# A change to a kernel

A Trainium2 kernel in raw Bass. Each change is traced through the code before it is run; then its result is given, and at the end why.

## The inputs

From the reference program:

~~~python
D_MODEL = 1024
BATCH = 1
SEQ = 256
DEPTH = 2
HEAD_DIM = 64
RET_HEADS = 4
FOX_HEADS = 4
RWKV_HEADS = 4
RET_W = RET_HEADS * HEAD_DIM
FOX_W = FOX_HEADS * HEAD_DIM
RWKV_W = RWKV_HEADS * HEAD_DIM
RET_CHUNK = 128
FOX_BLOCK = 128
ROPE_BASE = 10000.0
DECAY_LORA = 64
AAA_LORA = 64
GATE_LORA = 128
N_BRANCH = 3
D_FF = -(-(8 * D_MODEL) // (3 * 256)) * 256
NORM_EPS = 1e-6
RET_GN_EPS = 1e-5
RWKV_GN_EPS = 64e-5
RET_COLS = 4 * RET_W
FOX_COLS = 3 * FOX_W + FOX_HEADS
RWKV_COLS = 3 * RWKV_W + DECAY_LORA + AAA_LORA + GATE_LORA
GATE_COLS = N_BRANCH * D_MODEL
IN_COLS = RET_COLS + FOX_COLS + RWKV_COLS + GATE_COLS
GRID_W = 64
NQ_A = 4
NKV_A = 2
NQ_B = 4
NKV_B = 2
NH_C = 4
NQ_D = 4
NKV_D = 2
DIFF_DIM = HEAD_DIM // 2
BRANCH_W = 4 * HEAD_DIM
D_MIX = 4 * BRANCH_W
D_IN = (2 * NQ_A + 2 * NKV_A) * HEAD_DIM + (2 * NQ_B + 2 * NKV_B) * HEAD_DIM + 4 * NH_C * HEAD_DIM + (2 * NQ_D + 2 * NKV_D) * 2 * DIFF_DIM
Q_BLOCK = 128
WINDOW = 128
NA_KH = 8
NA_KW = 16
EPS = 1e-6
def setup_inputs(seed=0):
    out = dict(first_inputs(seed))
    for name, value in second_inputs(seed + 1).items():
        if name != "x":
            out[name + "_2"] = value
    return out
def setup_inputs(seed=0):
    import zlib
    import numpy as np
    out = dict(_drawn_inputs(seed))
    spreads = {}
    factors = {'ret_gn': 5.982,
     'fox_q_norm': 8.0,
     'fox_k_norm': 8.0,
     'rwkv_k_k': 8.0,
     'rwkv_k_a': 5.208,
     'rwkv_gn': 5.814,
     'norm_g_2': 6.055,
     'qn_a_2': 8.0,
     'kn_a_2': 8.0,
     'sink_b_2': 8.0,
     'rpb_c_2': 8.0,
     'lam_k1_2': 2.983,
     'lam_q2_2': 6.989,
     'lam_k2_2': 8.0,
     'subln_d_2': 8.0,
     'final_g_2': 2.783}
    for name, (base, spread) in spreads.items():
        noise = np.random.default_rng([zlib.crc32(name.encode()), seed]).standard_normal(out[name].shape)
        drawn = base * np.exp(spread * noise) if base else spread * noise
        out[name] = __import__('jax').numpy.asarray(drawn.astype(out[name].dtype))
    for name, factor in factors.items():
        out[name] = (out[name] * factor).astype(out[name].dtype)
    return out
~~~

## The kernel

This version passes the check below. Parts that the changes do not touch are left out, as marked.

~~~python
from contextlib import ExitStack
import numpy as np
import concourse.bass as bass
from concourse import mybir
F32 = mybir.dt.float32
F32R = mybir.dt.float32r
ALU = mybir.AluOpType
ACT = mybir.ActivationFunctionType
AX = mybir.AxisListType
P = 128
D = 1024
KT = D // P
# ... lines 13 to 24 left out
RING = 6
# ... lines 26 to 127 left out
        self.sem = ctx.enter_context(nc.semaphore(name)) if isinstance(name, str) else name
        self.per, self.step, self.credit = per, step, credit
    def after(self, layer, k):
        return self.sem, layer * (self.per * self.step) + (k + self.credit) * self.step
# ... lines 132 to 134 left out
def build(nc, x_in, w_in, w_fox, lora_w, p_all, w_out, w_gate_up, w_down, cols, vec1, mu, w_in2, w_out2,
          vec2, rpb, tables, out):
    with ExitStack() as ctx:
        def sb(name, shape):
            return ctx.enter_context(nc.sbuf_tensor(name, shape, F32))
        def sig(name, per, step=1, credit=0):
            return Signal(ctx, nc, name, per, step, credit)
# ... lines 142 to 148 left out
        ring = sb("ring", [P, RING, 2048])
# ... lines 150 to 195 left out
        in_high = [nc.alloc_sbuf_tensor_at(f"in_high{i}", [P, KT, 256], F32R, offset=ring_at + 8192 * (4 + i)) for i in range(2)]
        in_third = nc.alloc_sbuf_tensor_at("in_third", [P, KT, 256], F32R, offset=scratch_at + 4 * 2560)
        high2 = [(*in_high, in_third), (in_high[0], in_third, in_high[1])]
        in_low = [nc.alloc_sbuf_tensor_at(f"in_low{i}", [P, KT, 256], F32R, offset=ring_at + 8192 * i) for i in range(4)]
        wo_high = [nc.alloc_sbuf_tensor_at(f"out_high{q}", [P, 2, D], F32R, offset=o)
                   for q, o in enumerate((scratch_at + 4 * 12288, scratch_at, scratch_at + 4 * 7168, yT_at))]
        wo_low = [nc.alloc_sbuf_tensor_at(f"out_low{q}", [P, 2, D], F32R, offset=ring_at + 8192 * SLOT1[26 + q]) for q in range(4)]
        mT_high = nc.alloc_sbuf_tensor_at("merged_high", [P, KT, S], F32R, offset=scratch_at + 4 * 5120)
        mT_low = nc.alloc_sbuf_tensor_at("merged_low", [P, KT, S], F32R, offset=scratch_at + 4 * 2048)
        x_low = nc.alloc_sbuf_tensor_at("x_low", [P, KT, S], F32R, offset=x_at)
        x_kept = nc.dram_tensor("x_kept", (P, KT, S), F32, kind="Internal").ap()
        h_low = nc.alloc_sbuf_tensor_at("h_low", [P, KT, S], F32R, offset=scratch_at)
        ff_e = scratch[:, 6144:7168].rearrange("p (b c) -> p b c", b=2)
        ff_t = scratch[:, 7168:8192].rearrange("p (b c) -> p b c", b=2)
        a_split = [split(f"act_split{b}", scratch_at + 4 * at_, 512) for b, at_ in enumerate((8192, 10752))]
        def passes(a, b):
            return (a[0], b[0]), (a[0], b[1]), (a[1], b[0])
        sumsq = small[:, 2:4]
        rstd_x = small[:, 4:6]
        st = small[:, 16:512]
        consts_in = sig("consts_in", 0, 16)
        shift_in = sig("shift_table_in", 0, 16)
        late_in = sig("late_tables_in", 0, 16)
        x_in_s = sig("x_first_half_in", 0, 16)
        vec_in = sig("vec_in", 1, 16)
        vec2_in = sig("vec2_in", 1, 16)
        zeroed = sig("zeroed", 0)
        fox_g = sig("fox_gains", 1)
        lora_in = sig("lora_in", 3, 16)
        mu_in = sig("mu_in", 1, 16)
        wf_in = sig("wf_in", 1, 16)
        U1, U2 = [FFN_BASE[s] + (FF_IT + 1 - s // 3) // 2 for s in range(RING)], [SLOT2.count(s) for s in range(RING)]
        ring_in = [sig(f"ring_in{s}", U1[s], 16) for s in range(RING)]
        ring_in2 = [Signal(ctx, nc, ring_in[s].sem, U2[s], 16, credit=DEPTH * U1[s]) for s in range(RING)]
        def goes_on(first, per):
            return Signal(ctx, nc, first.sem, per, first.step, credit=DEPTH * first.per)
        class Norm:
            def __init__(self):
                self.high, self.low, self.sq = (sig(f"norm_{n}", 4) for n in ("high", "low", "squares"))
                self.folded, self.summed, self.sums, self.root, self.diag, self.spread, self.spread_out = \
                    (sig(f"norm_{n}", 1) for n in ("folded", "summed", "sums", "root", "diag", "spread", "spread_out"))
        norms = Norm()
        in_hi = sig("in_high_done", 23)
        in_hi2 = goes_on(in_hi, G2)
        in_lo = sig("in_low_done", 23)
        in_lo2 = goes_on(in_lo, G2)
        x_saved = sig("x_saved", 1, 16)
        x_back = sig("x_back", 1, 16)
        x_saved2, x_back2 = goes_on(x_saved, 1), goes_on(x_back, 1)
        first_in = sig("first_tables_in", 0, 16)
        x_in_b = sig("x_second_half_in", 0, 16)
        first_hi, first_lo = sig("first_halves_high", 0), sig("first_halves_low", 0)
        first_half_in = sig("first_half_in", 0, 16)
        second_half_in = sig("second_half_in", 0, 16)
        gains_in = sig("gains_in", 0, 16)
        g_full = sig("g_full", 23)
        g_out = sig("g_out", 23)
        f_gain = sig("f_weights_scaled", 1)
        f_full = sig("f_full", 1)
        f_part = sig("f_part", 1)
        f_parted = sig("f_parted", 1)
        f_out = sig("f_out", 1)
        ret_rot = sig("ret_rot", 1)
        ret_tp = sig("ret_tp", 2)
        ret_qk = sig("ret_qk", 2)
        ret_sc = sig("ret_sc", 4)
        ret_st = sig("ret_st", 4)
        ret_y = sig("ret_y", 1)
        ret_var = sig("ret_var", 1)
        ret_rstd = sig("ret_rstd", 1)
        ret_eg = sig("ret_eg", 1)
        y_ready = sig("y_ready", 2)
        y_tp = sig("y_tp", 2)
        y_T = sig("y_T", 3)
        fox_x = sig("fox_x", 1)
        fox_sp = sig("fox_sp", 1)
        fox_ss = sig("fox_ss", 1)
        fox_rstd = sig("fox_rstd", 1)
        fox_lf = sig("fox_lf", 1)
        fox_c = sig("fox_c", 1)
        fox_aug = sig("fox_aug", 1)
        fox_tp = sig("fox_tp", 4)
        fox_qk = sig("fox_qk", 4)
        class Att:
            def __init__(self, tag, items, branches, first=None):
                self.sc = goes_on(first.sc, items) if first else sig(f"{tag}_scored", items)
                self.mx = goes_on(first.mx, items) if first else sig(f"{tag}_maxed", items)
                self.ex = goes_on(first.ex, items) if first else sig(f"{tag}_exped", items)
                self.tp = goes_on(first.tp, 4 * branches) if first else sig(f"{tag}_ptrans", 4 * branches)
                self.pt = goes_on(first.pt, 4 * branches) if first else sig(f"{tag}_pcopied", 4 * branches)
                self.y = goes_on(first.y, branches) if first else sig(f"{tag}_y", branches)
                self.nm = goes_on(first.nm, 12) if first else sig(f"{tag}_normed", 4)
        fox = Att("fox", 4, 1)
        att = Att("att", 20, 4, fox)
        mixd = sig("diff_mixed", 4)
        rw_lo = sig("rw_low_done", 2)
        shift_ok = sig("shift_table", 0)
# ... lines 293 to 459 left out
        def head_pairs(r, first, heads):
            return [r[:, t, first + 2 * i:first + 2 * i + 2, :] for i in range(heads // 2) for t in range(NT)]
# ... lines 462 to 465 left out
        def _(sp):
# ... lines 467 to 475 left out
            for l in range(DEPTH):
                ll = slice(l, l + 1)
                for n in range(len(IN_STARTS)):
                    free = [g_full.after(l, n - 3)] if n >= 4 else [ffn_before(l, n)] if l else []
                    if l == 0 and n == 0:
                        half = slice(0, 1024)
                        load([first_half_in], [], 0, ring[:, 0, half], tile(w_in[ll, 0])[:, half])
                        half = slice(1024, 2048)
                        load(ring_in, [], 0, ring[:, 0, half], tile(w_in[ll, 0])[:, half])
                        sp.dma_start(fresh[:, 4:8], x_in[:, 4:8]).then_inc(x_in_b.sem, 16)
                    elif l == 0 and n == 1:
                        half = slice(0, 1024)
                        load([second_half_in], [], 0, ring[:, 1, half], tile(w_in[ll, 1])[:, half])
                        half = slice(1024, 2048)
                        load(ring_in, [], 1, ring[:, 1, half], tile(w_in[ll, 1])[:, half])
                    else:
                        load(ring_in, free, SLOT1[n], ring[:, SLOT1[n], :], tile(w_in[ll, n]))
# ... lines 493 to 500 left out
                for i, b in enumerate(BRANCHES):
                    s = SLOT1[23 + i]
                    load(ring_in, [g_full.after(l, 20 + i)], s, ring[:, s, :], tile(p_all[ll, b]))
                for q, free in ((0, g_full.after(l, 22)), (1, g_full.after(l, 23)), (3, g_full.after(l, 23)), (2, mg.after(l, 4))):
                    s = SLOT1[26 + q]
                    load(ring_in, [free], s, ring[:, s, :], tile(w_out[ll, q]))
                def ffn_loads(it, half, free):
                    b = 3 * half
                    load(ring_in, [free[0]], b, ring[:, b, :], block_tile(w_gate_up, ll, it, 0))
                    load(ring_in, [free[1]], b + 1, ring[:, b + 1, :], block_tile(w_gate_up, ll, it, 1))
                    load(ring_in, [free[2]], b + 2, ring[:, b + 2, :], block_tile(w_down, ll, it, 0))
# ... lines 512 to 519 left out
            for l in range(DEPTH):
                ll = slice(l, l + 1)
                for n in range(G2):
# ... lines 523 to 526 left out
                    load(ring_in2, free, SLOT2[n], ring[:, SLOT2[n], :], tile(w_in2[ll, n]))
# ... lines 528 to 532 left out
                for q, n in enumerate((10, 11, 12, 12)):
                    s = SLOT2[G2 + q]
                    load(ring_in2, [b_full.after(l, n)], s, ring[:, s, :], tile(w_out2[ll, q]))
# ... lines 536 to 540 left out
        def _(pe):
# ... lines 542 to 546 left out
                        last = mm(bank[4][:, t * 4:t * 4 + 4], squares[:, c, t * P:(t + 1) * P], tab["ones"][:, 0:4],
                                  start=c == 0, stop=c == 1)
                last.then_inc(norms.summed.sem, 1)
            def spread_roots(e):
                pe.wait_ge(*norms.diag.after(SPREADS.index(e), 1))
                for t in range(NT):
                    last = mm(bank[5][:, t * P:(t + 1) * P], tab["ones"], diag[:, t, :], start=True, stop=True)
                last.then_inc(norms.spread.sem, 1)
            def spread_last():
                pe.wait_ge(*norms.root.after(FINAL, 1))
                for b, done in ((5, norms.spread), (7, spread_two)):
                    for t in range(NT):
                        last = mm(bank[b][:, t * P:(t + 1) * P], rstd_x[:, t:t + 1].broadcast_to([P, P]), ident, start=True, stop=True)
                    last.then_inc(done.sem, 1)
            def split_operands(n, l=None):
                return (in_high[n % 2] if l is None else high2[l][n % 3]), in_low[n % 4]
            def token_major(w, out, t):
                for k in range(KT):
                    h = [v[:, k, t * P:(t + 1) * P] for v in (h_high, x_low)]
                    for i, (a, b) in enumerate(passes(h, [v[:, k, :] for v in w])):
                        last = mm(out, a, b, start=k == 0 and i == 0, stop=k == KT - 1 and i == 2)
                return last
            def half_pair(n, t, e, l=None, blocks=range(4)):
                w = [v[:].rearrange("p k n -> p (k n)").rearrange("p (k n) -> p k n", k=4) for v in split_operands(n, l)]
                for k in blocks:
                    c = n % 2 * 4 + k
                    if e is not None and n < 2 and t == 0 and k % 2 == 0:
                        pe.wait_ge(*norms.low.after(e, c // 2 + 1))
                    h = [v[:, c, t * P:(t + 1) * P] for v in (h_high, x_low)]
                    for i, (a, b) in enumerate(passes(h, [v[:, k, :] for v in w])):
                        last = mm(bank[(n - n % 2 + t) % 4][:], a, b, start=c == 0 and i == 0, stop=c == KT - 1 and i == 2)
                return last
            def warm_up(count):
                pe.wait_ge(zeroed.sem, 2)
                both = mix_high[3][:].rearrange("p k s -> p (k s)")
                for _ in range(count):
                    mm(bank[7][:], both[:, 0:P], both, start=True, stop=True)
            def begin(n):
                w_high, w_low = (v[:].rearrange("p k n -> p (k n)").rearrange("p (k n) -> p k n", k=4) for v in split_operands(n))
                def part(h, w, k):
                    for t in range(NT):
                        last = mm(bank[t][:], h[:, 4 * n + k, t * P:(t + 1) * P], w[:, k, :],
                                  start=n == 0 and k == 0 and w is w_high and h is h_high, stop=n == 1 and k == 3 and w is w_low)
                    return last
                for half in range(2):
                    pe.wait_ge(*norms.high.after(0, 2 * n + half + 1))
                    pe.wait_ge(*(first_hi.after(0, n + 1) if half == 0 else in_hi.after(0, n + 1)))
                    for k in (2 * half, 2 * half + 1):
                        part(h_high, w_high, k)
                for half in range(2):
                    pe.wait_ge(*norms.low.after(0, 2 * n + half + 1))
                    for k in (2 * half, 2 * half + 1):
                        part(x_low, w_high, k)
                for half in range(2):
                    pe.wait_ge(*(first_lo.after(0, n + 1) if half == 0 else in_lo.after(0, n + 1)))
                    for k in (2 * half, 2 * half + 1):
                        last = part(h_high, w_low, k)
                last.then_inc(g_full.sem, 1)
            def group(l, g):
                pe.wait_ge(*in_lo.after(l, g + 1))
                if g >= 4 and g % 2 == 0:
                    pe.wait_ge(*g_out.after(l, g - 2))
                for t in range(NT):
                    if g < PAIRED1:
                        last = half_pair(g, t, 2 * l)
                    else:
                        last = token_major(split_operands(g), bank[g % 4][:, t * 256:(t + 1) * 256], t)
                last.then_inc(g_full.sem, 1)
            def fill(l, first, end):
                for n in range(first, end):
                    g, half, k2 = 11 + n // 4, n // 2 % 2, n % 2
                    if n % 4 == 0:
                        pe.wait_ge(*in_lo.after(l, g + 1))
                        pe.wait_ge(*g_out.after(l, 10 if g == 12 else g - 3))
                    for k in range(4 * k2, 4 * k2 + 4):
                        w = [v[:, k, half * P:(half + 1) * P] for v in split_operands(g)]
                        for i, (a, b) in enumerate(passes(w, (h_high[:, k, :], x_low[:, k, :]))):
                            last = mm(bank[g % 4][:, half * 256:(half + 1) * 256], a, b,
                                      start=k == 0 and i == 0, stop=k == KT - 1 and i == 2)
                    if n % 4 == 3:
                        last.then_inc(g_full.sem, 1)
            def forget_cols(l):
                pe.wait_ge(*f_gain.after(l, 1))
                for half in range(2):
                    for q in range(4):
                        k = 4 * half + q
                        last = mm(bank[6][32 * q:32 * q + 32, 0:S], w_f32[:, k, :], fresh[:, k, :], start=half == 0, stop=half == 1)
                last.then_inc(f_part.sem, 1)
            def forget_sums(l):
                pe.wait_ge(*f_parted.after(l, 1))
                for t in range(NT):
                    last = mm(bank[6][:, t * NH:(t + 1) * NH], f_parts[:, t * P:(t + 1) * P], tab["part"], start=True, stop=True)
                last.then_inc(f_full.sem, 1)
# ... lines 640 to 935 left out
            def merge(l, i, blocks=range(4)):
# ... lines 937 to 940 left out
                w = ring[:, s, :].rearrange("p (k n) -> p k n", k=2)
# ... lines 942 to 971 left out
            def ffn(l):
                e = 2 * l + 1
                def gate_up(it, half, first=False):
                    for part in range(2):
                        pe.wait_ge(*w_lo[part].after(l, it + 1))
                        w = [w_split[part][:, e, :].rearrange("p (k n) -> p k n", k=KT) for e in range(2)]
                        for f in range(2):
                            for k in range(KT):
                                if first and part == 0 and f == 0 and k % 2 == 0:
                                    pe.wait_ge(*norms.low.after(e, k // 2 + 1))
                                h = (h_high[:, k, :], h_low[:, k, :])
                                for i, (a, b) in enumerate(passes([v[:, k, f * P:(f + 1) * P] for v in w], h)):
                                    last = mm(bank[2 * half + part][:, f * S:(f + 1) * S], a, b,
                                              start=k == 0 and i == 0, stop=k == KT - 1 and i == 2)
                            if first and part == 1 and f == 0:
                                spread_roots(e)
                        last.then_inc(ff_gu.sem, 1)
                        if first and part == 0:
                            sum_squares(e)
                def down(it, half, end=False, pair=2, first=False):
                    pe.wait_ge(*ff_act.after(l, it + 1))
                    pe.wait_ge(*w_lo[2].after(l, it + 1))
                    w = [w_split[pair][:, e, :].rearrange("p (k n) -> p k n", k=2) for e in range(2)]
                    for m in range(KT):
                        for k in range(2):
                            act_ = [a_split[half][:, e, k * S:(k + 1) * S] for e in range(2)]
                            for i, (a, b) in enumerate(passes([v[:, k, m * P:(m + 1) * P] for v in w], act_)):
                                last = mm(bank[4 + m // 2][:, m % 2 * S:(m % 2 + 1) * S], a, b,
                                          start=first and m % 2 == 0 and k == 0 and i == 0,
                                          stop=end and m % 2 == 1 and k == 1 and i == 2)
                        if end and m % 2:
                            last.then_inc(ff_end.sem, 1)
                    if not end:
                        last.then_inc(ff_dn.sem, 1)
                gate_up(0, 0, True)
                gate_up(1, 1)
                pe.wait_ge(*norms.spread_out.after(e, 1))
                down(0, 0, first=True)
                gate_up(2, 0)
                down(1, 1)
                with pe.Fori(0, FF_IT // 2 - 1) as j:
                    gate_up(j * 2 + 3, 1)
                    down(j * 2 + 2, 0)
# ... lines 1015 to 1021 stand in the diff
                    begin(1)
                    pe.wait_ge(first_in.sem, 16)
                    pe.wait_ge(zeroed.sem, 3)
                    sum_squares(0)
                else:
                    group(l, 0)
                    sum_squares(2 * l)
                    group(l, 1)
                forget_cols(l)
                group(l, 2)
                forget_sums(l)
                spread_roots(2 * l)
                group(l, 3)
                group(l, 4)
                rw_difference(l)
                group(l, 5)
                group(l, 6)
                rw_lora_transposes(l)
                group(l, 7)
                rw_lora_products(l)
                group(l, 8)
                rw_decay_sums(l)
                group(l, 9)
                ret_transposes(l)
                group(l, 10)
                ret_scores(l)
                fill(l, 0, 2)
                ret_out(l)
                fox_cumsum(l)
                fill(l, 2, 4)
                fox_transposes(l)
                fill(l, 4, 6)
                scores, weigh, values = attention(
                    l, fox, 0, 0, [(f_qk[0:HD + 2, 0, h, :], f_qk[0:HD + 2, 1, h, :]) for h in range(NH)], 1,
                    lambda kt, h: rf[:, kt, FOX0 + 2 * W4 + h * HD:FOX0 + 2 * W4 + (h + 1) * HD], causal=True)
                pe.wait_ge(*fox_qk.after(l, 4))
                scores(0, 1)
                fill(l, 6, 9)
                weigh(0)
                scores(2, 3)
                weigh(1)
                fill(l, 9, 11)
                values(0)
# ... lines 1065 to 1237 left out
        def _(act):
            f = nc.scalar.activation
            def norm(e, source, save=None):
                for j in range(4):
# ... lines 1242 to 1244 left out
                    for k in (2 * j, 2 * j + 1):
                        last = f(h_high[:, k, :], source[:, k, :], ACT.Copy, scale=gain[:, e, k:k + 1])
# ... lines 1247 to 1250 left out
            def sums(e):
                act.wait_ge(*norms.summed.after(e, 1))
                f(sumsq, bank[4][:, 0:8].rearrange("p (t c) -> p t c", t=NT)[:, :, 0], ACT.Copy).then_inc(norms.sums.sem, 1)
            def scaled(to, source, scale):
                for t in range(NT):
                    last = f(to[:, t], source[:, t], ACT.Copy, scale=scale[:, t:t + 1])
                return last
            def in_split2(l, n):
                act.wait_ge(*ring_in2[n % 4].after(l, n // 4 + 1))
                f(high2[l][n % 3][:], ring[:, n % 4, :].rearrange("p (k n) -> p k n", k=KT), ACT.Copy).then_inc(in_hi2.sem, 1)
            def in_split(l, n, slots, done):
                act.wait_ge(*slots[n % 4].after(l, n // 4 + 1))
                f(in_high[n % 2][:], ring[:, n % 4, :].rearrange("p (k n) -> p k n", k=KT), ACT.Copy).then_inc(done.sem, 1)
# ... lines 1264 to 1266 left out
            def out_high(l, q, half=None):
# ... lines 1268 to 1270 left out
                f(wo_high[q][:, c, :], ring[:, s, :].rearrange("p (k n) -> p k n", k=2)[:, c, :], ACT.Copy).then_inc(wo_hi.sem, 1)
            def merged_high(l, f2):
                act.wait_ge(*mg_out.after(l, 9 + f2))
                f(mT_high[:, 2 * f2:2 * f2 + 2, :], mT[:, 2 * f2:2 * f2 + 2, :], ACT.Copy).then_inc(mt_hi.sem, 1)
            def group(l, g, split=True):
                act.wait_ge(*g_full.after(l, g + 1))
                if g < 11:
                    in_split(l, g + 2, ring_in, in_hi)
# ... lines 1279 to 1283 left out
                if g < PAIRED1:
                    if g % 2:
                        to = rw[:, :, (g - 1) * 256:(g + 1) * 256] if g < 4 else rf[:, :, (g - 5) * 256:(g - 3) * 256]
                        for t in range(NT):
                            last = f(to[:, t], bank[(g - 1 + t) % 4][:], ACT.Copy, scale=rstd_x[:, t:t + 1])
                            if g < 4:
                                c = slice((g - 1) * 256, (g + 1) * 256)
                                last = f(rw_high[:, t, c], bank[(g - 1 + t) % 4][:], ACT.Copy, scale=rstd_x[:, t:t + 1])
# ... lines 1292 to 1294 left out
                else:
                    m = 2 * GATE_ORDER[g - 11]
                    f(gate[:, m:m + 2, :], b, ACT.Copy).then_inc(g_out.sem, 1)
                if 11 <= g < 21 and split:
                    in_split(l, g + 2, ring_in, in_hi)
                if g == 22:
                    fetch_x(l, x_saved, x_back)
            def gate_tanh(l, i):
                act.wait_ge(*gt_n.after(l, 2 * i + 2))
                g_ = gate[:, 16 - 8 * i:24 - 8 * i, :]
                f(g_, g_, ACT.Tanh, scale=0.5).then_inc(gt.sem, 1)
            def y_copy(l, b, tp_s, to, from_bank, done, scale=1.0):
                act.wait_ge(*tp_s.after(l, b + 1))
                f(to, from_bank[:].rearrange("p (c s) -> p c s", c=2), ACT.Copy, scale=scale).then_inc(done.sem, 1)
            def attention(l, a, i0, b0, comps, source, causal=False, sink=False):
                def exps(n):
                    act.wait_ge(*a.mx.after(l, i0 + n + 1))
                    if n >= 2:
                        if comps == 1:
                            act.wait_ge(*a.tp.after(l, b0 + n - 1))
                        else:
                            act.wait_ge(*mixd.after(l, n // 2))
                    for t in range(NT):
                        i = (i0 + n) * 2 + t
                        c = seen(t, causal)
                        last = f(a_p[:, n % 2, c], source(n)[:, c], ACT.Exp,
                                 bias=nmax[:, i:i + 1], accum_out=psum_[:, i:i + 1])
                    if sink:
                        last = f(st[:, 204 + 2 * n:206 + 2 * n], nmax[:, (i0 + n) * 2:(i0 + n) * 2 + 2], ACT.Exp, bias=v2("sink")[:, n:n + 1])
                    last.then_inc(a.ex.sem, 1)
                def copy(h):
                    act.wait_ge(*a.tp.after(l, b0 + h + 1))
                    w = seen(1, causal).stop
                    f(a_pt[:, h % 2, 0:w], bank[6][:, 0:w], ACT.Copy).then_inc(a.pt.sem, 1)
                return exps, copy
            act.dma_start(gain[:], cols).then_inc(gains_in.sem, 16)
            act.dma_start(table[:, 0:N_FIRST], tables[:, 0:N_FIRST]).then_inc(first_in.sem, 16)
            act.wait_ge(zeroed.sem, 1)
            f(small[:, 10:11], zeros[:, 0:1].bitcast(F32), ACT.Copy)
            act.wait_ge(gains_in.sem, 16)
            def first_high(j):
                act.wait_ge((x_in_s, x_in_b)[j // 2].sem, 16)
                for k in (2 * j, 2 * j + 1):
                    last = f(h_high[:, k, :], fresh[:, k, :], ACT.Copy, scale=gain[:, 0, k:k + 1])
                last.then_inc(norms.high.sem, 1)
# ... lines 1340 to 1347 stand in the diff
            first_high(3)
            second = ring[:, 1, :].rearrange("p (k n) -> p k n", k=KT)
            act.wait_ge(second_half_in.sem, 16)
            f(in_high[1][:, 0:4, :], second[:, 0:4, :], ACT.Copy).then_inc(first_hi.sem, 1)
            act.wait_ge(*ring_in[1].after(0, 1))
            f(in_high[1][:, 4:8, :], second[:, 4:8, :], ACT.Copy).then_inc(in_hi.sem, 1)
            for j in range(4):
                f(squares[:, 2 * j:2 * j + 2, :], fresh[:, 2 * j:2 * j + 2, :], ACT.Square).then_inc(norms.sq.sem, 1)
            act.dma_start(x_kept, fresh).then_inc(x_saved.sem, 16)
            for l in range(DEPTH):
                group(l, 0)
                group(l, 1)
                act.wait_ge(*f_part.after(l, 1))
                f(f_parts, bank[6][:, 0:S], ACT.Copy).then_inc(f_parted.sem, 1)
                group(l, 2)
                act.wait_ge(*f_full.after(l, 1))
                scaled(fx, bank[6][:, 0:2 * NH].rearrange("p (t h) -> p t h", t=NT), rstd_x).then_inc(f_out.sem, 1)
                for g in range(3, 5):
                    group(l, g)
                act.wait_ge(*rs_u.after(l, 1))
                f(rows4(lo)[:, :, 0:HD], rw[:, :, 3 * W4:3 * W4 + HD], ACT.Tanh)
                f(rows4(lo)[:, :, HD:2 * HD], rw[:, :, 3 * W4 + HD:3 * W4 + 2 * HD], ACT.Copy)
                f(rows4(lo)[:, :, 2 * HD:W4], rw[:, :, 3 * W4 + 2 * HD:4 * W4], ACT.Tanh, scale=0.5).then_inc(rl_e.sem, 1)
                group(l, 5)
                group(l, 6)
                act.wait_ge(*rl_tp.after(l, 1))
                for i in range(2):
                    last = f(w_lT[:, i, :], bank[4 + i][:, 0:S], ACT.Copy)
                last.then_inc(rl_T.sem, 1)
                group(l, 7)
                act.wait_ge(*rl_z.after(l, 2))
                f(w_lw_a, w_lw_a, ACT.Tanh, scale=0.5).then_inc(rl_ez.sem, 1)
                act.wait_ge(*rl_mm.after(l, 3))
                f(w_g, bank[4][:], ACT.Copy).then_inc(rl_g.sem, 1)
                group(l, 8)
                act.wait_ge(*rw_cum.after(l, 1))
                act.wait_ge(*rw_cx.after(l, 1))
                f(w_ep, bank[5][:], ACT.Exp)
                f(w_em, bank[5][:], ACT.Exp, scale=-1.0)
                f(w_ex, w_t1, ACT.Exp).then_inc(rw_ex.sem, 1)
                act.wait_ge(*rw_fs.after(l, 1))
                f(w_f3[:, 0:16], bank[6][:, 0:16], ACT.Copy).then_inc(rw_fc.sem, 1)
                act.wait_ge(*rw_fd.after(l, 1))
                f(w_fe, w_fe, ACT.Exp).then_inc(rw_fe.sem, 1)
                group(l, 9)
                for a in range(2):
                    act.wait_ge(*ret_tp.after(l, a + 1))
                    f(r_qkT[:, a], bank[(4, 7)[a]][:].rearrange("p (i s) -> p i s", i=2), ACT.Copy, scale=0.125 if a else 1.0)\
                        .then_inc(ret_qk.sem, 1)
                act.wait_ge(*fox_x.after(l, 1))
# ... lines 1398 to 1404 left out
                for a in range(2):
                    for t in range(NT):
                        act.wait_ge(*fox_tp.after(l, 2 * a + t + 1))
                        f(f_qk[0:HD + 2, a, :, t * P:(t + 1) * P],
                          bank[4 + 2 * a + t][0:HD + 2, :].rearrange("p (h s) -> p h s", h=NH), ACT.Copy)\
# ... lines 1410 to 1422 left out
                f(yT[:, 1], bank[7][:].rearrange("p (c s) -> p c s", c=2), ACT.Copy, scale=0.5).then_inc(y_T.sem, 1)
                y_copy(l, 0, y_tp, yT[:, 0], bank[6], y_T, 0.25)
                for t in range(NT):
                    for i, to in enumerate((m_art, m_bk)):
                        act.wait_ge(*rt_tp.after(l, 2 * t + i + 1))
                        f(to[t], bank[4 + 2 * t + i][:].rearrange("p (a b s) -> p a b s", a=2, b=2), ACT.Copy).then_inc(rt_T.sem, 1)
                def matrices_copied(t):
                    act.wait_ge(*rt_mat.after(l, 2 * t + 2))
                    for o in range(2):
                        last = f(m_at[:, t, o], bank[6 + o][:, 0:S].rearrange("p (a i c) -> p a i c", a=2, i=2), ACT.Copy)
# ... lines 1433 to 1444 left out
                for t in range(NT):
                    for c in range(2):
                        last = f(w_x[rows_of(c), t, 1], bank[6 + c][rows_of(c), t * S:(t + 1) * S].rearrange("p (h v) -> p h v", h=NH), ACT.Copy)
                last.then_inc(rt_akc.sem, 1)
                act.wait_ge(*rt_tx.after(l, 1))
                for t in range(NT):
                    for c in range(2):
                        last = f(m_tz[t][rows_of(c)], bank[4 + 2 * t + c][rows_of(c), :].rearrange("p (h c) -> p h c", h=NH), ACT.Copy)
# ... lines 1453 to 1455 left out
                for t in range(NT):
                    for c in range(2):
                        last = f(m_h[t][:, c], bank[4 + c][:, t * P:(t + 1) * P].rearrange("p (i v) -> p i v", i=2), ACT.Copy)
                last.then_inc(rt_hc.sem, 1)
                def output_copied(t):
                    act.wait_ge(*rt_y.after(l, t + 1))
                    for c in range(2):
                        last = f(w_y[rows_of(c), t * W4:(t + 1) * W4], bank[4 + c][rows_of(c), t * S:(t + 1) * S], ACT.Copy)
# ... lines 1464 to 1479 left out
                def high(part, it, half, use, used=None, pair=None):
# ... lines 1481 to 1483 left out
                    f(w_split[part if pair is None else pair][:, 0, :], ring[:, 3 * half + part, :], ACT.Copy).then_inc(w_hi[part].sem, 1)
# ... lines 1485 to 1506 left out
                for n in range(2):
                    act.wait_ge(*w_lo[1 + n].after(l, FF_IT - 1))
                    if l + 1 < DEPTH:
                        in_split(l + 1, n, ring_in, in_hi)
# ... lines 1511 to 1513 left out
            def pair_out(l, g):
                act.wait_ge(*b_full.after(l, g + 2))
                for t in range(NT):
                    last = f(z2[:, t, g * 256:(g + 2) * 256], bank[(g + t) % 4][:], ACT.Copy, scale=rstd_x[:, t:t + 1])
# ... lines 1518 to 1521 left out
            def turned(l, n, width, scale):
                for i, (to, cols, s_) in enumerate(((q_T, 512, scale), (k_T, width, 1.0))):
                    act.wait_ge(*b_tp.after(l, n + i + 1))
                    f(to[:, 0:cols // S, :], bank[4 + i][:, 0:cols].rearrange("p (h s) -> p h s", s=S), ACT.Copy, scale=s_)\
# ... lines 1526 to 1530 left out
            for l in range(DEPTH):
# ... lines 1532 to 1549 left out
                def out_high(q):
                    s = SLOT2[G2 + q]
                    act.wait_ge(*ring_in2[s].after(l, SLOT2[:G2 + q].count(s) + 1))
                    f(o2_high[q][:], ring[:, s, :].rearrange("p (k n) -> p k n", k=2), ACT.Copy).then_inc(o2_hi.sem, 1)
                def mixed_high(n):
                    act.wait_ge(*b_mT.after(l, n + 1))
                    f(mix_high[n][:], mixT[n], ACT.Copy).then_inc(mx_hi.sem, 1)
# ... lines 1557 to 1646 left out
                else:
# ... lines 1648 to 1651 left out
                    f(root[:], bank[4][:, 0:S], ACT.Copy).then_inc(last_parted.sem, 1)
# ... lines 1653 to 1656 left out
                    f(root[:], bank[7][:, 0:S], ACT.Copy).then_inc(last_root.sem, 1)
# ... lines 1658 to 1661 left out
        def _(dve):
            tt, ts, cp, red = nc.vector.tensor_tensor, nc.vector.tensor_scalar, nc.vector.tensor_copy, nc.vector.tensor_reduce
# ... lines 1664 to 1690 left out
            def spread(e):
                dve.wait_ge(*norms.spread.after(SPREADS.index(e), 1))
                cp(root[:], bank[5][:, 0:S]).then_inc(norms.spread_out.sem, 1)
                fence()
            def in_split2(l, n):
                dve.wait_ge(*in_hi2.after(l, n + 1))
                tt(in_low[n % 4][:], ring[:, n % 4, :].rearrange("p (k n) -> p k n", k=KT), high2[l][n % 3][:].bitcast(F32),
                   ALU.subtract).then_inc(in_lo2.sem, 1)
            def half_split2(l, n, half):
                dve.wait_ge(*in_hi2.after(l, n + 1))
                k = slice(4 * half, 4 * half + 4)
                last = tt(in_low[n % 4][:, k, :], ring[:, n % 4, :].rearrange("p (k n) -> p k n", k=KT)[:, k, :],
# ... lines 1703 to 1705 left out
            def half_split(l, n, half):
                dve.wait_ge(*in_hi.after(l, n + 1))
                k = slice(4 * half, 4 * half + 4)
                last = tt(in_low[n % 4][:, k, :], ring[:, n % 4, :].rearrange("p (k n) -> p k n", k=KT)[:, k, :],
                          in_high[n % 2][:, k, :].bitcast(F32), ALU.subtract)
                if half:
                    last.then_inc(in_lo.sem, 1)
            def in_split(l, n, high, low):
                dve.wait_ge(*high.after(l, n + 1))
                tt(in_low[n % 4][:], ring[:, n % 4, :].rearrange("p (k n) -> p k n", k=KT), in_high[n % 2][:].bitcast(F32),
# ... lines 1716 to 1776 left out
                        fence()
                        ts(m, m, v2("sink")[:, n:n + 1], -1.0, ALU.max, ALU.mult).then_inc(a.mx.sem, 1)
                    if comps == 2 and n % 2:
                        if n in mixing:
                            mixing[n](l)
                        mix_pair(l, a, n // 2)
                    if n in between:
                        between[n]()
                    if comps == 1 and n % 2:
                        normed(n - 1)
                        normed(n)
                    if n in splits:
                        splits[n](l)
            def mix_pair(l, a, h):
                dve.wait_ge(*a.ex.after(l, 12 + 2 * h + 2))
                c = psum_[:, 24 + 4 * h:28 + 4 * h]
                rec(c, c)
                fence()
                ts(c[:, 2:4], c[:, 2:4], nlam, None, ALU.mult)
                fence()
                if h >= 2:
                    dve.wait_ge(*a.tp.after(l, 12 + h - 1))
                for t in range(NT):
                    ts(b_w[:, h % 2, t * S:(t + 1) * S], a_p[:, 1, t * S:(t + 1) * S], c[:, 2 + t:3 + t], None, ALU.mult)
                fence()
                for t in range(NT):
                    o = b_w[:, h % 2, t * S:(t + 1) * S]
                    last = stt(o, a_p[:, 0, t * S:(t + 1) * S], c[:, t:t + 1], o, ALU.mult, ALU.add)
                last.then_inc(mixd.sem, 1)
            def normalise(sums):
                rec(sums, sums)
                fence()
                r = put(sums.rearrange("p (h t) -> p t h", t=NT), 3, HD)
                return tt(a_y.rearrange("p (t h c) -> p t h c", t=NT, h=NH),
                          bank[7][:].rearrange("p (t h c) -> p t h c", t=NT, h=NH), r, ALU.mult)
            nlam = st[:, 212:213]
            nc.vector.memset(zeros[:].bitcast(F32), 0.0).then_inc(zeroed.sem, 1)
            nc.vector.memset(mix_high[3][:].bitcast(F32), 1.0).then_inc(zeroed.sem, 1)
            nc.vector.memset(w_f32[:], 0.0)
            nc.vector.memset(kept[:], 0.0).then_inc(zeroed.sem, 1)
            dve.wait_ge(gains_in.sem, 16)
            def first_low_part(j):
                dve.wait_ge(*norms.high.after(0, j + 1))
# ... lines 1820 to 1829 stand in the diff
            first_low_part(3)
            second = ring[:, 1, :].rearrange("p (k n) -> p k n", k=KT)
            dve.wait_ge(first_hi.sem, 2)
            tt(in_low[1][:, 0:4, :], second[:, 0:4, :], in_high[1][:, 0:4, :].bitcast(F32), ALU.subtract).then_inc(first_lo.sem, 1)
            half_split(0, 1, 1)
            for l in range(DEPTH):
                fold(2 * l)
                dve.wait_ge(*wf_in.after(l, 1))
                tt(w_f32[:, :, 0:NH], w_f[:], put(gain[:, 2 * l, :], 2, NH), ALU.mult).then_inc(f_gain.sem, 1)
                in_split(l, 2, in_hi, in_lo)
                if l == 0:
                    dve.wait_ge(first_in.sem, 16)
                diagonal(2 * l)
                in_split(l, 3, in_hi, in_lo)
                spread(2 * l)
                def projected_low(i):
                    dve.wait_ge(*g_out.after(l, 2 * i + 2))
                    c = slice(512 * i, 512 * i + 512)
                    tt(rw_low[:, :, c], rw[:, :, c], rw_high[:, :, c].bitcast(F32), ALU.subtract).then_inc(rw_lo.sem, 1)
                in_split(l, 4, in_hi, in_lo)
                projected_low(0)
                in_split(l, 5, in_hi, in_lo)
                if l == 0:
                    dve.wait_ge(shift_in.sem, 16)
                    for i, n in enumerate(("dshift", "carry")):
                        last = cp(shift[:, i], tab[n])
                    last.then_inc(shift_ok.sem, 1)
                projected_low(1)
                def heads(ap):
                    return ap.rearrange("p t (h c) -> p t h c", c=HD)
                dve.wait_ge(*f_out.after(l, 1))
                dve.wait_ge(*vec_in.after(l, 1))
                tt(fx, fx, put(v1("f_bias"), 1, NT), ALU.add)
                fence()
                stt(f_sp, fx, -1.0, fx, ALU.mult, ALU.min).then_inc(fox_x.sem, 1)
                ts(v1("fox_q"), v1("fox_q"), HD ** -0.5, None, ALU.mult)
                in_split(l, 6, in_hi, in_lo)
                dve.wait_ge(*x_saved.after(l, 1))
                dve.wait_ge(*mu_in.after(l, 1))
                tmp = [lo, w_ex, w_t1, w_t2]
                for i in range(4):
                    dve.wait_ge(*rs_d.after(l, i + 1))
                    tt(tmp[i], bank[4 + i][:], w_mu[:, (i % 2) * 512:(i % 2 + 1) * 512], ALU.mult)
                fence()
                for i in range(4):
                    c = rw[:, i // 2, (i % 2) * 512:(i % 2 + 1) * 512]
                    last = tt(c, c, tmp[i], ALU.add)
                last.then_inc(rs_u.sem, 1)
                fence()
# ... lines 1879 to 1888 left out
                in_split(l, 7, in_hi, in_lo)
# ... lines 1890 to 1896 left out
                in_split(l, 8, in_hi, in_lo)
# ... lines 1898 to 1903 left out
                in_split(l, 9, in_hi, in_lo)
# ... lines 1905 to 1919 left out
                in_split(l, 10, in_hi, in_lo)
# ... lines 1921 to 1933 left out
                in_split(l, 11, in_hi, in_lo)
# ... lines 1935 to 1956 left out
                cp(f_qa[:, :, :, HD + 1:HD + 2], c_sum)
                ts(f_ka[:, :, :, HD:HD + 1], c_sum, -1.0, None, ALU.mult).then_inc(fox_aug.sem, 1)
                in_split(l, 12, in_hi, in_lo)
                head_sums(r_y.rearrange("p (g c) -> p g c", c=HD), c8, st[:, 32:40]).then_inc(ret_var.sem, 1)
                in_split(l, 13, in_hi, in_lo)
# ... lines 1962 to 1973 left out
                in_split(l, 15, in_hi, in_lo)
# ... lines 1975 to 2097 left out
                def out_low(q):
                    dve.wait_ge(*wo_hi.after(l, q + 2))
                    tt(wo_low[q][:], ring[:, SLOT1[26 + q], :].rearrange("p (k n) -> p k n", k=2), wo_high[q][:].bitcast(F32),
# ... lines 2101 to 2112 left out
                def low(part, it, half, pair=None):
                    dve.wait_ge(*w_hi[part].after(l, it + 1))
                    w = w_split[part if pair is None else pair]
                    tt(w[:, 1, :], ring[:, 3 * half + part, :], w[:, 0, :].bitcast(F32), ALU.subtract)\
# ... lines 2117 to 2123 left out
                def ff_silu(it, half):
# ... lines 2125 to 2132 left out
                    cp(a_split[half][:, 0, :], t_)
# ... lines 2134 to 2167 left out
                for n in range(2):
                    if l + 1 < DEPTH:
                        in_split(l + 1, n, in_hi, in_lo)
# ... lines 2171 to 2178 left out
            for l in range(DEPTH):
# ... lines 2180 to 2198 left out
                def out_low(q, k):
                    dve.wait_ge(*o2_hi.after(l, q + 1))
                    tt(o2_low[q][:, k], ring[:, SLOT2[G2 + q], k * D:(k + 1) * D], o2_high[q][:, k].bitcast(F32), ALU.subtract)\
# ... lines 2202 to 2251 left out
                rope(q_rot, q_t1, q_t2, qk6(2560), 6, "half", 16).then_inc(b_rot.sem, 1)
# ... lines 2253 to 2298 left out
        def _(pool):
# ... lines 2300 to 2315 left out
            for l in range(DEPTH):
# ... lines 2317 to 2324 left out
                def out_low(q, half, hi):
                    pool.wait_ge(*wo_hi.after(l, hi))
                    for c in (slice(0, D // 2), slice(D // 2, D)):
                        nc.gpsimd.tensor_tensor(wo_low[q][:, half, c], ring[:, SLOT1[26 + q], half * D + c.start:half * D + c.stop],
# ... lines 2329 to 2359 left out
def kernel(**inputs):
# ... lines 2361 to 2378 left out
    for first, step, n in ((0, 2, "mix_norm"), (1, 2, "ffn_norm"), (2 * DEPTH, 1, "norm_g_2")):
        for l in range(DEPTH):
            cols[:, first + step * l] = a[n][l].reshape(KT, P).T
# ... lines 2382 to 2385 left out
    def head_columns(first):
        return first + (order[:, None] * HD + np.arange(HD)).reshape(-1)
# ... lines 2388 to 2421 left out
~~~

## The check

Each version is built for the chip and then run in the instruction-level simulator with its race detector on. The run must end, and the outputs must be finite and agree with the reference within bounds. A version can fail by a data race, a semaphore race, a deadlock, NaN or inf, wrong values, a read of memory that it has not written, or a refusal by the build. The simulator fills memory that was never written with NaN and refuses most reads of bytes that still belong to an earlier tile.

## Change 1, to the kernel above

~~~diff
--- before.py
+++ after.py
@@ -1015,7 +1015,7 @@
                     gate_up(j * 2 + 4, 0)
                     down(j * 2 + 3, 1)
                 down(FF_IT - 1, 0, True, pair=0)
-            warm_up(16)
+            warm_up(14)
             for l in range(DEPTH):
                 if l == 0:
                     begin(0)
@@ -1340,8 +1340,6 @@
             first_high(0)
             first_high(1)
             first = ring[:, 0, :].rearrange("p (k n) -> p k n", k=KT)
-            act.wait_ge(first_half_in.sem, 16)
-            f(in_high[0][:, 0:4, :], first[:, 0:4, :], ACT.Copy).then_inc(first_hi.sem, 1)
             act.wait_ge(*ring_in[0].after(0, 1))
             f(in_high[0][:, 4:8, :], first[:, 4:8, :], ACT.Copy).then_inc(in_hi.sem, 1)
             first_high(2)
@@ -1820,10 +1818,12 @@
                 for k in (2 * j, 2 * j + 1):
                     last = stt(x_low[:, k, :], fresh[:, k, :], gain[:, 0, k:k + 1], h_high[:, k, :].bitcast(F32), ALU.mult, ALU.subtract)
                 last.then_inc(norms.low.sem, 1)
+            first = ring[:, 0, :].rearrange("p (k n) -> p k n", k=KT)
+            dve.wait_ge(first_half_in.sem, 16)
+            cp(in_high[0][:, 0:4, :], first[:, 0:4, :]).then_inc(first_hi.sem, 1)
             first_low_part(0)
             first_low_part(1)
-            dve.wait_ge(first_hi.sem, 1)
-            first = ring[:, 0, :].rearrange("p (k n) -> p k n", k=KT)
+            fence()
             tt(in_low[0][:, 0:4, :], first[:, 0:4, :], in_high[0][:, 0:4, :].bitcast(F32), ALU.subtract).then_inc(first_lo.sem, 1)
             half_split(0, 0, 1)
             first_low_part(2)
~~~

### Trace

1. The hunks in order.
 - PE: `warm_up(16)` becomes `warm_up(14)`; bank 7 and mix_high[3] only.
 - ACT: the wait on `first_half_in` and the copy into `in_high[0][:, 0:4, :]` with `.then_inc(first_hi.sem, 1)` are removed.
 - DVE: a `first` view, a wait on `first_half_in` and a `cp` into `in_high[0][:, 0:4, :]` with `.then_inc(first_hi.sem, 1)` are added ahead of `first_low_part(0)`.
 - DVE: `dve.wait_ge(first_hi.sem, 1)` and the later `first` view are replaced by `fence()` before the `tt` into in_low[0].

2. warm_up. Does anything count the matmuls? The loop body is `mm(bank[7][:], both[:, 0:P], both, start=True, stop=True)` with no increment, and its wait `zeroed.sem, 2` stands. Two fewer leave the same kind of contents in bank 7. Only timing changes. Closed.

3. Legality and source of the new copy. It reads ring fp32 in SBUF and writes F32R in SBUF, 4 x 256 elements per partition. DVE already writes F32R through `cp(a_split[half][:, 0, :], t_)`. The source bytes come from `load([first_half_in], [], 0, ring[:, 0, half], ...)` with half 0:1024, which is k 0..3 of 256 columns. `dve.wait_ge(first_half_in.sem, 16)` covers them. Closed.

4. DVE read after its own write. The `tt` reads in_high[0][:, 0:4] written by `cp`. The Trainium skill's VectorE page says that a same-engine read after write needs a semaphore or an intervening op. Between them stand four `stt` ops of the two `first_low_part` calls and `fence()`, whose body is left out. The fence's use after dependent writes elsewhere supports the order. No fault is shown here.

5. The removed ACT wait. ACT's next copy reads `first[:, 4:8, :]` after `act.wait_ge(*ring_in[0].after(0, 1))`, value 16, and that load covers 1024:2048. It needs nothing from the first half. Closed by that wait.

6. Reuse of in_high[0]. ACT's `in_split(0, 2)` rewrites slot 0, and the first half's earlier writer is now DVE. ACT's `group(0, 0)` first waits g_full >= 1. PE raises that after `begin(0)`, which waits `first_lo.after(0, 1)`, raised by the DVE `tt` behind the copy and the fence. The overwrite is ordered. Reuse of ring slot 0 still stands behind the same chain of g_full waits. Closed.

7. Who raises first_hi, and what does each wait prove? `sig("first_halves_high", 0)` has step 1, so `after(0, k)` means >= k. Increments now:
 - DVE: `cp(in_high[0][:, 0:4, :], ...).then_inc(first_hi.sem, 1)`.
 - ACT: `f(in_high[1][:, 0:4, :], ...).then_inc(first_hi.sem, 1)`.
 Before the change both came from ACT's FIFO, so value 1 always meant slot 0. Waits now:
 - PE `begin(0)`, half 0: >= 1, meaning in_high[0] ready.
 - PE `begin(1)`, half 0: >= 2.
 - DVE before in_low[1]: >= 2.

8. Can ACT's increment come first? ACT's path is first_high(0), first_high(1), wait ring_in[0] >= 16, copy of the upper half, first_high(2), first_high(3), wait `second_half_in.sem, 16`, copy, increment. The waits inside are on x_in_s, x_in_b, ring_in[0] and second_half_in, all DMA, plus gains_in and the early `zeroed.sem, 1`. None follows DVE's copy. The four printed SP loads for n = 0 and 1 pass an empty wait list, so no DVE dependency arrives through them.
 DVE's path is memsets, wait gains_in, wait first_half_in, copy. Nor does it follow ACT. DMA completion adds no rescue: the DMA page says completion is not FIFO per issuing engine, and in any case DVE could simply lag.
 With DVE delayed, ACT raises first_hi from 0 to 1; PE has norms.high >= 1, passes the >= 1 wait, and `part(h_high, w_high, 0)` reads in_high[0][:, 0:2] unwritten. Either increment can satisfy this one wait.

9. The waits for 2 need both increments, so they remain sound whichever arrives first. Does another PE wait before the read cover DVE's copy? `norms.high` is raised by ACT; `norms.low` and `first_lo`, which do follow DVE, come only in the later loops of `begin`. warm_up's `zeroed.sem, 2` precedes the copy. Nothing closes it.

10. Forecast. The sole fault is the shared counter first_hi: two unordered engines raise it, and PE's >= 1 wait in `begin(0)` can be met by either. In usual timing DVE raises it much earlier, so values would probably be right and no hang occurs, but the ambiguity is present on every schedule for the detector. The unordered read of in_high[0] is its consequence; the semaphore itself is what is met first. A semaphore race is expected.

Verdict before the run: it fails with a semaphore race (chance of passing: 5 in 100).

### Result

The version failed with a semaphore race.

~~~text
SemaphoreRace: Activation (I-7504) increments semaphore 133:first_halves_high from 1 to 2 and is not ordered after PE (I-470)'s wait for it >= 1, which can be met by DVE (I-8746) (incremented it to 1) and also by this update: on hardware the wait may pass after either.
~~~

## Trying a fix

Steps 7 and 8 found this: Activation (I-7504) raises first_halves_high (133) from 1 to 2, unordered against DVE (I-8746) and PE (I-470)'s wait for 1. A repair must place ACT's increment after DVE's; one ACT wait does so, with DVE's copy kept.

~~~diff
--- before.py
+++ after.py
@@ -1347,4 +1347,5 @@
             second = ring[:, 1, :].rearrange("p (k n) -> p k n", k=KT)
             act.wait_ge(second_half_in.sem, 16)
+            act.wait_ge(*first_hi.after(0, 1))
             f(in_high[1][:, 0:4, :], second[:, 0:4, :], ACT.Copy).then_inc(first_hi.sem, 1)
             act.wait_ge(*ring_in[1].after(0, 1))
~~~

ACT's only increment of first_hi now follows DVE's, so value 1 always means in_high[0] is copied, and the waits for 2 keep their count. DVE reaches its copy through gains_in and first_half_in alone, neither of which follows ACT's second copy, so no cycle arises. The remaining risk is a second fault behind the first, such as the left-out body of fence() failing to order the copy before the subtraction. Chance of passing: 91 in 100.

The patched version passed the check.

The pass confirms that ACT's wait closes the race and deadlocks nothing in the simulator; the patched version was not run on a chip. It cures the fault. The try says a repair "must place ACT's increment after DVE's"; that is one way, since a separate semaphore for the `in_high[1]` half would also do. The patch gives up the independence of ACT's second copy from DVE's. No run tested `warm_up(14)` or `fence()` alone.

## Why change 1 failed

Among increments of 1, as here, one that a wait did not count is safe only if ordered after that wait or after the increments it counted. Before the change, one engine's program order gave the second. A chip could be harmed too (not run): the Trainium skill's overview says engines run in parallel and synchronize only through semaphores. A late DVE would let PE read `in_high[0][:, 0:4, :]` with DVE's copy unfinished, which is possible rather than certain.

The trace in hindsight. The forecast was right. Steps 7 and 8 decided it, and step 9 rightly excluded the other PE waits. The message confirms the order that step 10 thought usual, DVE first and Activation second, and shows that the checker objects even then. Step 4 rested on the left-out body of `fence()`; the patched version keeps those lines and passed, which settles it for the simulator only. Step 8 used the printed loads, with some lines of the SP and Activation blocks left out.

To carry over. When an instruction that increments a counting semaphore moves to another engine, list every remaining incrementer and check each intermediate wait value: if increments from two unordered engines can meet it, the wait no longer names one producer.
